# A change to a kernel

A Trainium2 kernel in raw Bass. Each change is traced through the code before it is run; then its result is given, and at the end why.

## The inputs

From the reference program:

~~~python
D_MODEL = 1024
BATCH = 1
SEQ = 256
DEPTH = 2
N_MEM = 256
D_MIX = D_MODEL
HGRN_DK = 128
HGRN_DV = 128
HGRN_WIDTH = D_MIX // 2
HGRN_HEADS = HGRN_WIDTH // HGRN_DV
HGRN_KW = HGRN_HEADS * HGRN_DK
FOX_DH = 64
FOX_WIDTH = D_MIX - HGRN_WIDTH
FOX_HEADS = FOX_WIDTH // FOX_DH
CHUNK = 64
Q_BLOCK = 128
D_FF = 2816
CROSS_HEADS = 4
CROSS_DH = D_MODEL // CROSS_HEADS
EPS = 1e-6
N_IN = 2 * HGRN_KW + 2 * HGRN_WIDTH + 3 * FOX_WIDTH + FOX_HEADS
SB_HEADS = 4
SB_HEAD_DIM = 64
RET_HEADS = 4
RET_QK_DIM = 64
RET_V_DIM = 128
RET_CHUNK = 128
ROPE_BASE = 10000.0
POOL_GROUPS = 4
POOL_GROUP_DIM = 64
POOL_WINDOWS = (2, 4, 8, 16)
N_BRANCHES = 3
SB_W = SB_HEADS * SB_HEAD_DIM
RET_QK_W = RET_HEADS * RET_QK_DIM
RET_V_W = RET_HEADS * RET_V_DIM
POOL_W = POOL_GROUPS * POOL_GROUP_DIM
SPLITS = (SB_W, SB_W, SB_W, RET_QK_W, RET_QK_W, RET_V_W, RET_V_W, POOL_W, N_BRANCHES * D_MODEL)
D_IN = SB_W * 3 + RET_QK_W * 2 + RET_V_W * 2 + POOL_W + N_BRANCHES * D_MODEL
def setup_inputs(seed=0):
    out = dict(first_inputs(seed))
    for name, value in second_inputs(seed + 1).items():
        if name != "x":
            out[name + "_2"] = value
    return out
def setup_inputs(seed=0):
    import zlib
    import numpy as np
    out = dict(_drawn_inputs(seed))
    spreads = {}
    factors = {'cross_norm': 6.251,
     'mem_norm': 3.914,
     'g_ffn1_2': 4.267,
     'pool_scale_2': 21.243,
     'g_ffn2_2': 35.432,
     'g_final_2': 23.091,
     'g_mix_2': 4.209}
    for name, (base, spread) in spreads.items():
        noise = np.random.default_rng([zlib.crc32(name.encode()), seed]).standard_normal(out[name].shape)
        drawn = base * np.exp(spread * noise) if base else spread * noise
        out[name] = __import__('jax').numpy.asarray(drawn.astype(out[name].dtype))
    for name, factor in factors.items():
        out[name] = (out[name] * factor).astype(out[name].dtype)
    return out
~~~

## The kernel

This version passes the check below. Parts that the changes do not touch are left out, as marked.

~~~python
from contextlib import ExitStack
import numpy as np
import concourse.bass as bass
from concourse import mybir
F32 = mybir.dt.float32
F32R = mybir.dt.float32r
I32 = mybir.dt.int32
ALU = mybir.AluOpType
ACT = mybir.ActivationFunctionType
AX = mybir.AxisListType.X
P = 128
SEQ, DM, DFF, DEPTH = 256, 1024, 2816, 2
# ... lines 13 to 55 left out
PIECES = 2 * TB
# ... lines 57 to 64 left out
def constants():
# ... lines 66 to 91 left out
    for n, win in enumerate(POOL_WINDOWS):
        for m, (sb, tb) in enumerate(((0, 0), (0, 1), (1, 1))):
            S, T = s + sb * P, t + tb * P
# ... lines 95 to 98 left out
def build(nc, x, mem, gains, table_a, table_b, eye, lb, out_norm, f_bias, w_pool, pool_scale, W, out):
    with ExitStack() as ctx:
# ... lines 101 to 153 left out
        LAST_ORDER = (0, 2, 1, 3)
# ... lines 155 to 171 left out
        ps = ctx.enter_context(nc.psum_tensor("ps", [P, 8, 512], F32))
        ACC, G, TR = 0, 4, 6
# ... lines 174 to 209 left out
        xn_ready = sem("xn_ready")
# ... lines 211 to 221 left out
        vstep = sem("vstep")
# ... lines 223 to 239 left out
        br_piece, br_used = sem("br_piece"), sem("br_used")
        stored = sem("stored")
        def unit(b, l, off, c=0):
# ... lines 243 to 245 left out
        def use(b, l, off, c=0):
# ... lines 247 to 271 left out
        def wait_unit(eng, b, l, off, c=0):
# ... lines 273 to 361 left out
        def _(pool):
            for l in range(DEPTH):
# ... lines 364 to 368 left out
                for n in range(NL):
# ... lines 370 to 375 left out
                    if n < NL - 1:
                        last = pool.tensor_tensor(e[:, :, m:2 * m], g[:, :, m:2 * m], end, ALU.subtract)
# ... lines 378 to 386 left out
                for t in range(TB):
                    pool.tensor_tensor(piece(xn, t), tmp2[:, t * 512:(t + 1) * 512], hg[:, t * 512:(t + 1) * 512], ALU.mult).then_inc(xn_ready, 1)
# ... lines 389 to 393 left out
        def _(act):
# ... lines 395 to 427 left out
            def last_norm():
# ... lines 429 to 434 left out
                for h in range(2):
                    if h:
                        act.wait_ge(last_inverse, 1)
                        act.wait_ge(xn_ready, PIECES * turn_no(1, DEPTH, 0) + 1)
# ... lines 439 to 447 left out
                act.wait_ge(xn_ready, PIECES * turn_no(1, DEPTH, 0) + PIECES - 1)
# ... lines 449 to 451 left out
            def next_gain(b, n, T):
                act.wait_ge(xn_ready, PIECES * (xn_no(b, T) + 1))
# ... lines 454 to 463 left out
            def ffn(b, l, off, e, T, n, add):
                f = ffn_no(b, l, e)
                def first_silu(u):
                    for t in range(TB):
                        if t == 0:
                            wait_unit(act, b, l, u)
                        act.activation(silu_g[:, t, :], ps[:, ACC + 2 * t, 0:256], ACT.Silu,
                                       scale=stat[:, 0, 2, t:t + 1]).then_inc(silu_done, 1)
                def first_evac():
                    act.wait_ge(act_turned, f + 1)
                    act.activation(aT_hi[:, :, :, :], ps[:, ACC + 1, :].rearrange("p (k t c) -> p k t c", k=2, t=TB),
# ... lines 475 to 486 left out
                if b == l == e == 0:
                    def rounded(i):
                        h, t = divmod(i, 2)
                        act.wait_ge(xn_ready, i + 1)
# ... lines 491 to 509 left out
                if (b, l, e) == (0, DEPTH - 1, 1):
                    act.wait_ge(xn_ready, PIECES * (T + 1))
# ... lines 512 to 532 left out
                row_out(row_no(b, l, (0, ROWS[b] - 1)[e]), ACC + 3)
# ... lines 534 to 561 left out
            for l in range(DEPTH):
# ... lines 563 to 637 left out
                o2 = ps[:, ACC + 2:ACC + 4, :].rearrange("p a c -> p (a c)")
# ... lines 639 to 688 left out
                for i in (0, 1):
                    act.wait_ge(turned, PIECES * T3 + 1 + i)
                    act.activation(hT_hi[:, :, 4 + 2 * i:6 + 2 * i, :], ps[:, ACC + 2 + i, :].rearrange("p (k t c) -> p t k c", k=2, t=TB),
# ... lines 692 to 819 left out
        def _(pe):
# ... lines 821 to 835 left out
            def turn_piece(b, T, i, banks=(TR, TR + 1)):
                h, t = divmod(i, 2)
                pe.wait_ge(xn_ready, PIECES * xn_no(b, T) + i + 1)
# ... lines 839 to 845 left out
            def first_turn(i):
                h, t = divmod(i, 2)
                pe.wait_ge(x_loaded[i], 16)
                if h:
                    pe.wait_ge(xn_ready, i - 1)
# ... lines 851 to 882 left out
            def tokens_unit(b, l, off, c, k0, banks, first, last, T=None, then=(), before_second=None):
# ... lines 884 to 889 left out
                for t in range(TB):
# ... lines 891 to 893 left out
                        wait_piece(T, k0, t)
                    for k in range(4):
                        if first_unit and t == 0 and k == 2:
                            wait_weights(b, l, off, c)
                        mm = split_product(ps[:, banks[t], :], hT_hi[:, t, k0 + k, :], hT_lo[:, t, k0 + k, :],
                                           whi[:, s, k, :], wlo[:, s, k, :], first and k == 0, last and k == 3)
                    if t == TB - 1:
                        mm.then_inc(unit_done, 1)
                    if then and then[t]:
                        then[t]()
            def wide_unit(b, l, off, c, k0, first, last, gate_first=False):
                s = slot_of(b, l, off)
                pe.wait_ge(hi_ready, unit(b, l, off, c) + 1)
                both = [hT[:, k0 + k].rearrange("p v t c -> p (v t c)") for k in range(4)]
                for n0, n1 in ((0, 2), (2, 4)) if gate_first else ((0, 4),):
                    tiles = [(n, k) for n in range(n0, n1) for k in range(4)]
                    for n, k in tiles:
                        pe.matmul(ps[:, G + n, :], whi[:, s, k, n * P:(n + 1) * P], both[k], start=first and k == 0, stop=False, skip_group_check=True)
                    if n0 == 0:
                        wait_weights(b, l, off, c)
                    for n, k in tiles:
                        mm = pe.matmul(ps[:, G + n, 0:SEQ], wlo[:, s, k, n * P:(n + 1) * P], both[k][:, 0:SEQ], start=False, stop=last and k == 3,
                                       skip_group_check=True)
                    if n1 == 2:
                        mm.then_inc(gate_made, 1)
                mm.then_inc(unit_done, 1)
            def features_unit(b, l, off, k0, banks, first, last, T=None, then={}, before_second=None, apart=False):
                s = slot_of(b, l, off)
                wait_weights(b, l, off)
                if T is not None and not apart:
                    wait_piece(T, k0, TB - 1)
                def product(n, at, start):
                    cols = slice(n * P, (n + 1) * P)
                    o = ps[:, banks[n // 2], n % 2 * SEQ:(n % 2 + 1) * SEQ].rearrange("p (t c) -> p t c", t=TB)
                    for k in range(4):
                        mm = split_product(o[:, at], whi[:, s, k, cols], wlo[:, s, k, cols], hT_hi[:, at, k0 + k, :], hT_lo[:, at, k0 + k, :],
                                           first and k == 0 and start, last and k == 3)
                    return mm
                if apart:
                    for t in range(TB):
                        wait_piece(T, k0, t)
                        for n in range(2):
                            mm = product(n, slice(t, t + 1), t == n == 0)
                    if 1 in then:
                        then[1]()
                for n in range(2 if apart else 0, 4):
                    if n == 2 and before_second:
                        before_second()
                    mm = product(n, slice(0, TB), n % 2 == 0)
                    if n < 3 and n in then:
                        then[n]()
                mm.then_inc(unit_done, 1)
                if 3 in then:
                    then[3]()
            def tall_unit(b, l, off, lhs, bank, first, last, c=0, T=None, k0=0, signal=None, then={}, order=range(PIECES)):
                s = slot_of(b, l, off)
                wait_weights(b, l, off, c)
                for i, at in enumerate(order):
                    half, t = divmod(at, 2)
                    if T is not None and half == 0:
                        wait_piece(T, k0, t)
                    for k in range(2):
                        hi, lo = lhs(k)
                        mm = split_product(ps[:, bank + 2 * t + half, :], hi[:, t], lo[:, t],
                                           whi[:, s, 2 * k + half, :], wlo[:, s, 2 * k + half, :], first and k == 0, last and k == 1)
                    if i == PIECES - 1:
                        mm.then_inc(unit_done, 1)
                    elif signal is not None:
                        mm.then_inc(signal, 1)
                    if i in then:
                        then[i]()
            def from_hT(k0):
                return lambda k: (hT_hi[:, :, k0 + k, :], hT_lo[:, :, k0 + k, :])
            def rest_of(b, T):
                return tuple((lambda i=i: turn_piece(b, T, i)) for i in (2, 3))
            def turn_ahead(b, T):
                return {} if T is None else {2: lambda: turn_piece(b, T, 0), 3: lambda: turn_piece(b, T, 1)}
            def output(b, l, off, T, T_next=None, taken=None):
                def rest():
                    turn_piece(b, T, 2)
# ... lines 974 to 980 stand in the diff
                tall_unit(b, l, off + 3, from_hT(6), ACC, False, True, signal=acc_done, then=turn_ahead(b, T_next))
            def row(r, n, bank=TR):
                pe.wait_ge(inv_ready, n + 1)
                for t in range(TB):
                    mm = pe.transpose(ps[:, bank, t * P:(t + 1) * P], stat[:, 0, 2, t:t + 1].broadcast_to([P, P]), ident[:, :])
                mm.then_inc(row_made, 1)
            def ffn(b, l, off, e, T, n, T_next=None):
                f = ffn_no(b, l, e)
                r = row_no(b, l, (0, ROWS[b] - 1)[e])
                def turn_act():
                    pe.wait_ge(prod_ready, PRODS * f + TB)
                    for k in range(2):
                        for t in range(TB):
                            mm = pe.transpose(ps[:, ACC + 1, (2 * k + t) * P:(2 * k + t + 1) * P], prod[:, t, k * P:(k + 1) * P], ident[:, :])
                    mm.then_inc(act_turned, 1)
                def down(off, c, step, first, last):
                    lhs = from_hT(4) if last else lambda k: (aT_hi[:, k], aT_lo[:, k])
                    pe.wait_ge(act_lo, FF_STEPS * f + step + 1)
                    tall_unit(b, l, off, lhs, ACC, first, last, c, signal=acc_done if last else None,
                              then=turn_ahead(b, T_next) if last else {},
                              order=LAST_ORDER if last and T_next is None else range(PIECES))
                def step_(off, c, step, gate_first=False):
                    pe.wait_ge(up_sum, WIDE * f + step - 1)
                    for k in range(2):
                        wide_unit(b, l, off + k, c, 4 * k, k == 0, k == 1, gate_first and k == 1)
                    down(off + 2, c, step - 1, False, False)
                if b == l == e == 0:
                    first_tokens((ACC, ACC + 2))
                else:
                    tokens_unit(b, l, off, 0, 0, (ACC, ACC + 2), True, False, T, rest_of(b, T))
                tokens_unit(b, l, off + 1, 0, 4, (ACC, ACC + 2), False, True, T)
                wide_unit(b, l, off + 2, 0, 0, True, False)
                turn_act()
                row(r, n, ACC + 3)
                wide_unit(b, l, off + 3, 0, 4, False, True)
                pe.wait_ge(row_ready, r + 1)
                down(off + 4, 0, 0, True, False)
                with pe.Fori(0, FF_STEPS - 3) as c:
                    step_(off + 5, c, c + 2)
                step_(off + FFN_UNITS - 4, 0, FF_STEPS - 1, True)
                down(off + FFN_UNITS - 1, 0, FF_STEPS - 1, False, True)
            def chunk(b, l, off, pair, features, before=None, T=None, then=(), between=None):
                if before is not None:
                    wait_taken(pe, b, l, before)
                for k in range(2):
                    if features:
                        features_unit(b, l, off + k, 4 * k, (pair, pair + 1), k == 0, k == 1, T)
                    else:
                        tokens_unit(b, l, off + k, 0, 4 * k, (pair, pair + 1), k == 0, k == 1, T, then[2 * k:2 * k + 2])
                    if k == 0 and between:
                        between()
            for l in range(DEPTH):
                T0, T1, T2, T3, T4, T5, T6 = (turn_no(0, l, j) for j in range(7))
                if l == 0:
                    first_turn(0)
                    keep_busy(BUSY[1])
                ffn(0, l, A_FFN1, 0, T0, norm_no(0, l, 0), T1)
                NG = len(LEVELS) + 2
                def level_products(n):
                    bank = ACC + 2 * (n % 2)
                    if n < 2:
                        wait_taken(pe, 0, l, n + 1)
                    else:
                        pe.wait_ge(lev_kept, l * NG + n - 1)
                    if n == 0:
                        pe.wait_ge(h_key, H_HEADS * (l + 1))
                        pe.wait_ge(h_query, l + 1)
                        a, c = tmp1, hq
                    else:
                        pe.wait_ge(lev_ready, l * (NG - 1) + n)
                        a = c = lev(n - 1)
                    if n < NG - 1:
                        for g in range(H_HEADS * TB):
                            for s, t in ((0, 1),) if n == 1 else ((0, 0), (1, 1)):
                                at = [slice(g * P + 64 * i, g * P + 64 * i + 64) for i in (s, t)]
                                mm = pe.matmul(ps[64 * s:64 * s + 64, bank + g // 4, g % 4 * P + 64 * t:g % 4 * P + 64 * t + 64],
                                               a[:, at[0]], c[:, at[1]], start=True, stop=True)
                    else:
                        for h in range(H_HEADS):
                            mm = pe.matmul(ps[:, bank, h * P:(h + 1) * P], a[:, 2 * h * P:(2 * h + 1) * P],
# ... lines 1061 to 1073 left out
                then = {0: rest_of(0, T1), 6: levels((), (), (2, 3), ()), 7: levels((4, 5), (), (6, 7), (8,))}
                before = {4: 0, 6: 3, 7: 4}
                for i, features in enumerate((False, True, True, None, True, True, False, False)):
                    if features is not None:
# ... lines 1078 to 1081 left out
                        chunk(0, l, hybrid(i), HYBRID_PAIRS[i], features, before.get(i), T1 if i == 0 else None, then.get(i, ()), between.get(i))
# ... lines 1083 to 1115 left out
                def fox_out(p):
                    pe.wait_ge(a_pT, l * X_HEADS + 2 * p + 2)
                    heads = [(ps[64 * n:64 * n + 64, ACC + 2 + p // 2, p % 2 * SEQ:(p % 2 + 1) * SEQ], 2 * p + n) for n in range(2)]
# ... lines 1119 to 1130 left out
                def hgrn_out():
# ... lines 1132 to 1136 left out
                    for h in range(H_HEADS):
                        v = [hv[:, t * 512 + h * P:t * 512 + (h + 1) * P] for t in range(TB)]
                        o = [ps[:, ACC + 2 + t, h * P:(h + 1) * P] for t in range(TB)]
# ... lines 1140 to 1154 left out
                tokens_unit(0, l, A_V, 0, 0, KV_BANKS[2], True, False, then=(slot(7), slot(8)), before_second=free(8))
                tokens_unit(0, l, A_V + 1, 0, 4, KV_BANKS[2], False, True, then=(slot(9), slot(10)))
                tokens_unit(0, l, A_V + 2, 0, 0, KV_BANKS[3], True, False, then=(None, turn_mixed), before_second=free(9))
                tokens_unit(0, l, A_V + 3, 0, 4, KV_BANKS[3], False, True)
                pe.wait_ge(xn_ready, PIECES * (T3 + 1))
# ... lines 1160 to 1162 left out
                tall_unit(0, l, A_OUT, from_hT(0), ACC, True, False, then={0: free(10), 1: mixed(3), 2: mixed(4)}, order=(0, 2, 1, 3))
                tall_unit(0, l, A_OUT + 1, from_hT(2), ACC, False, False)
                tall_unit(0, l, A_OUT + 2, from_hT(4), ACC, False, False)
                tall_unit(0, l, A_OUT + 3, from_hT(6), ACC, False, True, signal=acc_done, then=turn_ahead(0, T4))
# ... lines 1167 to 1179 left out
                def cross_turn(h):
                    pe.wait_ge(xn_ready, PIECES * T5 + h + 1)
# ... lines 1182 to 1214 left out
                tall_unit(0, l, A_O, from_hT(0), ACC, True, False,
                          then={0: lambda: cross_turn(2), 1: lambda: cross_out(2), 2: lambda: cross_turn(3)})
                tall_unit(0, l, A_O + 1, from_hT(2), ACC, False, False, then={0: lambda: cross_out(3)})
                pe.wait_ge(turn_lo, PIECES * T5 + 3)
                tall_unit(0, l, A_O + 2, from_hT(4), ACC, False, False)
                pe.wait_ge(turn_lo, PIECES * T5 + 4)
                tall_unit(0, l, A_O + 3, from_hT(6), ACC, False, True, signal=acc_done, then=turn_ahead(0, T6))
                ffn(0, l, A_FFN2, 1, T6, norm_no(0, l, 4), T6 + 1)
            for l in range(DEPTH):
# ... lines 1224 to 1329 left out
                tall_unit(1, l, B_BR, from_hT(0), 0, True, True, then={1: pool_groups})
# ... lines 1331 to 1333 left out
                tall_unit(1, l, B_BR + 1, from_hT(6), 4, True, True)
                pe.wait_ge(br_used, 2 * l + 1)
                tall_unit(1, l, B_BR + 2, from_hT(2), 0, True, False)
                tall_unit(1, l, B_BR + 3, from_hT(4), 0, False, True, signal=br_piece, then=turn_ahead(1, T2))
# ... lines 1338 to 1340 left out
        def _(dve):
# ... lines 1342 to 1356 left out
            def first_features(i):
# ... lines 1358 to 1361 left out
                dve.tensor_tensor(piece(xn, i).rearrange("p (k c) -> p k c", k=4), ps[:, TR + t, :].rearrange("p (k c) -> p k c", k=4),
                                  hst[:, 0, 4 * h:4 * h + 4].unsqueeze(2).broadcast_to([P, 4, P]), ALU.mult).then_inc(xn_ready, 1)
# ... lines 1364 to 1374 left out
            def gained(A, n, i, joint=False):
# ... lines 1376 to 1378 left out
                dve.tensor_tensor(piece(xn, i), piece(xres, i), (joint_gain if joint else gain)[:, i // 2 * 512:(i // 2 + 1) * 512],
                                  ALU.mult).then_inc(xn_ready, 1)
# ... lines 1381 to 1405 left out
            def add(b, l, j, i, off, factor):
# ... lines 1407 to 1411 left out
                dve.scalar_tensor_tensor(out=piece(xres, i), in0=ps[:, ACC + 2 * t + h, :],
# ... lines 1413 to 1422 left out
            def scaled_out(b, l, u, pair, r, parts):
# ... lines 1424 to 1427 left out
                for dst, scale in parts:
                    d = dst.rearrange("p (f c) -> p f c", c=SEQ)
                    F = d.shape[1]
                    last = dve.scalar_tensor_tensor(out=d, in0=src[:, at:at + F, :], scalar=scale,
# ... lines 1432 to 1434 left out
            def ffn(b, l, off, e, T, n):
                f = ffn_no(b, l, e)
                def first_product():
                    for t in range(TB):
                        dve.wait_ge(silu_done, PRODS * f + t + 1)
                        dve.scalar_tensor_tensor(out=prod[:, t, :], in0=ps[:, ACC + 2 * t, 256:512], scalar=0.5,
                                                 in1=silu_g[:, t, :], op0=ALU.mult, op1=ALU.mult).then_inc(prod_ready, 1)
                def first_rest():
                    dve.wait_ge(act_hi, FF_STEPS * f + 1)
                    dve.tensor_tensor(aT_lo[:, :, :, :], ps[:, ACC + 1, :].rearrange("p (k t c) -> p k t c", k=2, t=TB),
# ... lines 1445 to 1461 left out
                def rest(stp, hi=aT_hi, lo=aT_lo):
# ... lines 1463 to 1496 left out
                with dve.Fori(0, FF_STEPS - 2) as c:
# ... lines 1498 to 1502 left out
                    rest(c + 1)
# ... lines 1504 to 1506 left out
                rest(FF_STEPS - 1, last_aT(hT_hi), last_aT(hT_lo))
# ... lines 1508 to 1514 left out
            def last_output(off):
                seen, acc = PIECES * add_no(1, DEPTH, -1), (PIECES - 1) * acc_no(1, DEPTH - 1, ADDS[1] - 1)
                dve.wait_ge(gain_loaded, 16 * norm_no(1, DEPTH, 0))
                for n, i in enumerate(LAST_ORDER):
# ... lines 1519 to 1523 left out
                    dve.scalar_tensor_tensor(out=piece(xres, i), in0=ps[:, ACC + 2 * t + h, :], scalar=stat[:, 0, 2, t:t + 1], in1=piece(xres, i),
# ... lines 1525 to 1533 left out
                    dve.tensor_tensor(piece(xn, i), piece(xres, i), gain[:, h * 512:(h + 1) * 512], ALU.mult).then_inc(xn_ready, 1)
                i = LAST_ORDER[1]
                dve.wait_ge(last_inverse, 1)
                dve.wait_ge(xn_ready, PIECES * turn_no(1, DEPTH, 0) + 2)
# ... lines 1538 to 1555 left out
            dve.wait_ge(xn_ready, 1)
            dve.tensor_copy(hT_hi[:, 0, 0:4, :], piece(xn, 0).rearrange("p (k c) -> p k c", k=4)).then_inc(turn_hi, 1)
            first_rest_of(0)
            for l in range(DEPTH):
# ... lines 1560 to 1584 left out
                for i in range(PIECES):
                    dve.scalar_tensor_tensor(out=piece(xn, i), in0=piece(memx, i), scalar=stat[:, 1, 2, i % 2:i % 2 + 1],
                                             in1=gain[:, i // 2 * 512:(i // 2 + 1) * 512], op0=ALU.mult, op1=ALU.mult).then_inc(xn_ready, 1)
# ... lines 1588 to 1627 left out
                for h in range(H_HEADS):
                    last = dve.scalar_tensor_tensor(out=head(hk, h), in0=head(hk, h), scalar=lb_l[:, 1, h:h + 1], in1=head(cum, h),
# ... lines 1630 to 1637 left out
                def keep(n):
                    bank = ACC + 2 * (n % 2)
# ... lines 1640 to 1669 left out
                dve.tensor_copy(attx, ps[:, ACC + 2 * ((NG - 1) % 2), :]).then_inc(lev_kept, 1)
# ... lines 1671 to 1677 left out
                for at in GATE_LO:
                    last = dve.scalar_tensor_tensor(out=gate[at], in0=fcs_c, scalar=-1.0, in1=gate[GATE_HI[0]].bitcast(F32), op0=ALU.mult, op1=ALU.subtract)
# ... lines 1680 to 1725 left out
                dve.wait_ge(xn_ready, PIECES * T3 + 2)
                dve.sem_inc(xn_ready, 2)
# ... lines 1728 to 1730 left out
                for i in (0, 1):
                    dve.wait_ge(turn_hi, PIECES * T3 + 3 + i)
                    at = lambda m: m[:, :, 4 + 2 * i:6 + 2 * i, :]
                    dve.tensor_tensor(at(hT_lo), ps[:, ACC + 2 + i, :].rearrange("p (k t c) -> p t k c", k=2, t=TB), at(hT_hi).bitcast(F32),
# ... lines 1735 to 1745 left out
                def queries(i, dst):
                    wait_unit(dve, 0, l, A_Q + 2 * i + 1)
                    dve.wait_ge(row_ready, row_no(0, l, 2) + 1)
                    for n, bank in enumerate(Q_BANKS[i]):
                        last = dve.scalar_tensor_tensor(
# ... lines 1751 to 1757 left out
                def cross_norm(h):
# ... lines 1759 to 1762 left out
                    dve.tensor_tensor(p, p, sst[:, 4, 2 * h:2 * h + 2].unsqueeze(2).broadcast_to([P, TB, SEQ]), ALU.mult).then_inc(xn_ready, 1)
# ... lines 1764 to 1791 left out
            for l in range(DEPTH):
# ... lines 1793 to 1806 left out
                for t, tmp in enumerate((st1, st3)):
# ... lines 1808 to 1811 left out
                    for o, a, c in zip(q, (x1, x2, x2, x1), (cos, sin, cos, sin)):
                        last = dve.tensor_tensor(o, a, c, ALU.mult)
# ... lines 1814 to 1827 left out
                def softplus(out_, op0, op1):
                    for at, z in zs:
                        o, b = (m[:, at].rearrange("p (a c) -> p a c", a=2) for m in (out_, st1))
                        last = dve.scalar_tensor_tensor(out=o, in0=z, scalar=0.0, in1=b, op0=op0, op1=op1)
# ... lines 1832 to 1869 left out
                for k in range(2):
                    last = dve.scalar_tensor_tensor(out=hT_lo[:, :, 6 + k, :], in0=ps[:, G, k * 256:(k + 1) * 256].rearrange("p (t c) -> p t c", t=TB),
# ... lines 1872 to 1890 left out
                for t in range(TB):
                    last = dve.tensor_tensor(xn[:, t, :], xn[:, t, :], tmp(t), ALU.add)
# ... lines 1893 to 1895 left out
                for i in range(PIECES):
# ... lines 1897 to 1905 left out
                    dve.tensor_tensor(piece(xn, i), piece(xn, i), piece(br_tmp.rearrange("p (t d) -> p t d", t=TB), i), ALU.add).then_inc(xn_ready, 1)
# ... lines 1907 to 1947 left out
~~~

## The check

Each version is built for the chip and then run in the instruction-level simulator with its race detector on. The run must end, and the outputs must be finite and agree with the reference within bounds. A version can fail by a data race, a semaphore race, a deadlock, NaN or inf, wrong values, a read of memory that it has not written, or a refusal by the build. The simulator fills memory that was never written with NaN and refuses most reads of bytes that still belong to an earlier tile. The race detector takes semaphore waits and drains, with what follows from them, as order. Queue order serves between TensorE's matmuls and transposes, except in the row-tile case below; on another engine it does not order a compute instruction's write after an earlier compute instruction's read, whatever the distance. It also counts as data races, when nothing orders them, two engines on one PSUM bank and 32-partition quadrant, reads included; two matmuls from different row tiles of one tiling mode into one bank and quadrant; and two Pool instructions in which different Q7 cores both read or both write the same 16 partitions, the cores being counted from each operand's start partition. A wait on an engine's compute instruction covers its earlier compute instructions. Most reads of SBUF or PSUM bytes last written under another tensor's name are refused, padding included.

## Change 1, to the kernel above

~~~diff
--- before.py
+++ after.py
@@ -974,7 +974,7 @@
                     turn_piece(b, T, 3)
                     if taken is not None:
                         wait_taken(pe, b, l, taken)
-                tall_unit(b, l, off, from_hT(0), ACC, True, False, 0, T, 0, then={1: rest})
+                tall_unit(b, l, off, from_hT(0), ACC, True, False, 0, T, 0, then={1: rest}, order=(0, 2, 1, 3))
                 tall_unit(b, l, off + 1, from_hT(2), ACC, False, False)
                 wait_piece(T, 4, 1)
                 tall_unit(b, l, off + 2, from_hT(4), ACC, False, False)
~~~

### Trace

1. The diff has one hunk, in `output`. The first `tall_unit` (unit `off`, `from_hT(0)`, bank base `ACC` = 0, `T` given, `then={1: rest}`) gains `order=(0, 2, 1, 3)`. It touches PSUM banks 0 to 3, the `wait_piece` calls, and the place of `rest`, which turns pieces 2 and 3 and may call `wait_taken`. No tensor, semaphore or shape is added.

2. The loop by hand uses `half, t = divmod(at, 2)` and bank `2*t + half`. Before: at=0 writes bank 0, at=1 bank 2, then `rest`, then at=2 writes bank 1 and at=3 bank 3. After: at=0 writes bank 0, at=2 bank 1, then `rest`, then at=1 writes bank 2 and at=3 bank 3. The write to bank 1 therefore moves in front of `rest`.

3. Are the operands of the moved product ready? At=2 has t=0 and reads `hi[:, 0]`, `lo[:, 0]` for k0 + k = 0 and 1, which lie in piece 0. `wait_piece(T, k0, t)` ran for t=0 on the first trip, when half was 0. At=1 still runs its own wait for t=1 on the third trip, before at=3. The weights are `whi[:, s, 2*k + half, :]`, covered by `wait_weights` ahead of the loop. The operands are covered.

4. Are the accumulation flags sound? `first and k == 0` starts each of the four banks once, and each trip owns one bank. Later units continue with `first` False. `unit_done` is attached at i == 3, and `signal` is None in this call, so no intermediate count changes. That closes.

5. Can the earlier `rest` close a cycle? `turn_piece(b, T, 2)` and `turn_piece(b, T, 3)` wait on `xn_ready` for pieces 2 and 3. Their producers use the preceding branch products. The displaced at=1 product sends no signal, so its delay removes no printed increment. The slot waits inside `turn_piece` are on left-out lines. No cycle appears.

6. Who last used bank 1? In block 1, `tall_unit(1, l, B_BR + 3, from_hT(4), 0, False, True, signal=br_piece, then=turn_ahead(1, T2))` fills banks 0, 2, 1, 3 for pieces 0, 1, 2, 3. The Vector loop `for i in range(PIECES)` ends each piece with the add of `br_tmp` into `xn` and `xn_ready`. Its PSUM reads stand on left-out lines, and so does the call of `output`. The names `br_piece` and `T2` point to that loop as the reader and to `output` as the next user of these banks.

7. What ordered the bank 1 overwrite before the change? `pe.wait_ge(xn_ready, PIECES * xn_no(b, T) + i + 1)` with i=2 means piece 2 has been added, so its bank 1 read is over. With i=3 the same covers bank 3. Both stood in `rest`, before at=2 and at=3. Bank 0 was covered by piece 0's turning and bank 2 by piece 1's.

8. What orders it now? Besides `wait_weights`, the printed waits ahead of at=2 are the one for piece 0 and, from `turn_ahead` in the preceding unit, `xn_ready` for pieces 0 and 1. Neither count reaches piece 2. After piece 1's increment, Vector goes on to piece 2 while TensorE may write bank 1. The two are different engines on one bank and all quadrants, which the Trainium skill's PSUM page calls a collision, not a stall.

9. Could the wait for piece 0's low half cover it? If Vector made every branch piece before that low half, `wait_piece` for t=0 would imply that the bank 1 read had ended. The position of that low half is on left-out lines. Per-piece signals and turning ahead allow it to come earlier, and no printed line forces it after piece 2.

10. Is `wait_taken` weakened too? `taken` defaults to None and its passed value is left out. If given, it no longer precedes the bank 1 write, although it still precedes banks 2 and 3.

11. Operands, flags and progress close. The remaining fault is the bank 1 overwrite, displaced ahead of the piece 2 wait that guarded it. The forecast is a PSUM data race, with doubt because the Vector order of the low half is not printed.

Verdict before the run: it fails with a data race (chance of passing: 36 in 100).

### Result

The version failed with a data race.

~~~text
PsumBankConflict: PSUM bank conflict (core 0): PE WRITE(ps) and the earlier DVE READ(ps) both use PSUM bank 1, partitions 0-31, and nothing orders them: the earlier instruction is DVE instruction #1009 and engine PE is only synchronized with DVE instructions through #1008.
Prior Instruction I-12915 : DVE TensorTensor wait:S[br_piece]>=3 out=[dt.float32@arena_set+12800:[[18432, 128], [1, 512]]] in=[dt.float32@ps_set+512:[[4096, 128], [1, 512]], dt.float32@arena_set+9216:[[18432, 128], [1, 512]]] op=AluOpType.mult  update:S[vstep]++1
Current Instruction I-9103 :  PE Matmult out=[dt.float32@ps_set+512:[[4096, 128], [1, 512]]] in=[dt.float32r@whi_set+512:[[6144, 128], [1, 512]], dt.float32r@hT_set:[[4096, 128], [1, 128]]] start_tensor_calc=True stop_tensor_calc=False tile_size=(128, 128) tile_position=(0, 0) 
~~~

## Trying a fix

Steps 7 and 8 found this: the TensorE write I-9103 to bank 1 lacks the piece 2 wait, so Vector read #1009, gated by `br_piece` >= 3, stays unordered past #1008. A repair must run `rest` before trip 1, retaining piece 1's wait ahead of it.

~~~diff
--- before.py
+++ after.py
@@ -971,9 +971,10 @@
             def output(b, l, off, T, T_next=None, taken=None):
                 def rest():
+                    wait_piece(T, 0, 1)
                     turn_piece(b, T, 2)
                     turn_piece(b, T, 3)
                     if taken is not None:
                         wait_taken(pe, b, l, taken)
-                tall_unit(b, l, off, from_hT(0), ACC, True, False, 0, T, 0, then={1: rest}, order=(0, 2, 1, 3))
+                tall_unit(b, l, off, from_hT(0), ACC, True, False, 0, T, 0, then={0: rest}, order=(0, 2, 1, 3))
                 tall_unit(b, l, off + 1, from_hT(2), ACC, False, False)
                 wait_piece(T, 4, 1)
~~~

Bank 1 is again written after the waits for pieces 1, 2 and 3 and after `wait_taken`, as before the change, while the order 0, 2, 1, 3 stays. The added `wait_piece` keeps any reliance of the left-out turning lines on piece 1's wait. Only the product of trip 2 moves behind `rest`; it carries no signal, so a deadlock is unlikely. The left-out lines leave a small risk. Chance of passing: 91 in 100.

The patched version passed the check.

The run confirms that moving `rest` ahead of at=2 orders the bank 1 write after its reader; the patched version was not run on a chip. The patch cures the fault and keeps the new order, but adds more order than the message needs: all of `rest` and the added `wait_piece(T, 0, 1)` now precede the second trip. The try's "must" is too strong: what the message asks for is a wait that covers the read of bank 1 before its write, such as the one for piece 2, and not the whole of `rest`. The try's reason guesses at left-out lines.

## Why change 1 failed

The deciding rule is in the check and on the Trainium skill's PSUM page: TensorE writing a bank and quadrant while Vector reads it is not arbitrated and raises `PSUM_COLLISION`. Before the change, `rest` ran ahead of at=2, so its wait for piece 2 protected bank 1. A chip would be exposed to that error or wrong data whenever the two overlap; not run there.

The trace in hindsight. The forecast was right. Steps 7 and 8 decided it, and the message confirms them.

One remark is false, though the forecast does not rest on it: step 10 says that `wait_taken` still precedes banks 2 and 3, but before the change at=1 wrote bank 2 ahead of `rest`, so only for bank 3 is that order kept; for bank 2 it is new.

Step 6 inferred the Vector read of bank 1 from names, since those lines are left out; the message shows that read, waiting on `br_piece`. Step 9 left open whether piece 0's low half followed every branch piece; the message shows that nothing TensorE had waited for covered that read. The slot waits in step 5 and `taken` in step 10 stay untested by this result; the patched version puts `wait_taken`, where `taken` is given, back ahead of the bank 1 write.

To carry over. When a change reorders the PSUM banks that a matmul loop overwrites, check for each bank that the wait covering its last reader still comes before the first write, including waits hidden in callbacks run between trips.
